# Two-block trunk with windowed pooling, gated layers and stick-breaking attention

A Trainium2 kernel in Tile, and a series of changes to it. Each change is traced through the code, then its result is given.

The kernel works on four chunks of 512 tokens: the generator `stream` yields once per matmul for projections, gates and the `kvq` passes, while the main loop runs attention slots with `front`, `turn` and `gather` and lets `fill` advance the stream between them. Most matmul operands are split into a rounded high part and a remainder, and the tensor engine sums their products in PSUM banks of the tags `psd`, `psl` and `pso`. Queries, keys and value differences go through DRAM scratch tiles; delayed stores are released by `pass_time`, and `marks` tells `begin` when a group of heads may be loaded. In the attention phase `held_in_order` keeps the tensor engine's instructions in program order, while other engines are ordered by data dependences and by the slots of each tag. Each `q` or `k` pass leaves four `finish` closures in `lag`, which transpose its four `row` tiles later and write `qd` or `kd`.

## The inputs

The reference program's inputs, by name, type and shape:

~~~text
x: float32 [1, 2048, 1024]
p: float32 [2, 1, 2048, 256]
a_norm: float32 [1, 1024]
a_w_in: float32 [1, 1024, 2048]
a_w_group: float32 [1, 4, 256, 256]
a_scale: float32 [1, 1024]
a_w_out: float32 [1, 1024, 1024]
kv_norm: float32 [1024]
w_kv: float32 [1024, 2048]
k_norm: float32 [64]
b_norm: float32 [1, 1024]
b_w_in: float32 [1, 1024, 2048]
b_q_norm: float32 [1, 64]
b_w_out: float32 [1, 1024, 1024]
ple_w: float32 [2, 256, 1024]
ple_gate_w: float32 [2, 1024, 1024]
~~~

## The kernel

This version passes the check below.

~~~python
import heapq
from collections import deque
from contextlib import ExitStack
import concourse.bass as bass
import concourse.tile as tile
from concourse import mybir
from concourse._compat import with_exitstack
from concourse.masks import make_identity
F32 = mybir.dt.float32
F32R = mybir.dt.float32r
AF = mybir.ActivationFunctionType
ALU = mybir.AluOpType
AX = mybir.AxisListType
P = 128
D = 1024
S = 2048
KT = D // P
NH = 16
HD = 64
W5 = 512
WB = 256
NSUB = S // W5
EPS = 1e-6
WIN = (2, 4, 8, 16)
HALO = 16
UNITS = 9
LAG_T, LAG_G = 3, 4
def f(ap):
    return ap.bitcast(F32)
@with_exitstack
def trunk_kernel(ctx, tc, x, p, a_norm, wu_t, wz_a, w_group, a_scale, a_w_out, kv_norm, w_kv,
                 k_norm, b_norm, b_w_q, b_w_z, b_q_norm, b_w_out, ple_a, ple_b, gate_a, gate_b, out):
    nc = tc.nc
    V, A, G = nc.vector, nc.scalar, nc.gpsimd
    state = {"solo": True, "boot": True, "hold": False, "turn": 0, "lo": 0, "since": 0, "until": 0, "next": 0}
    class T:
        @staticmethod
        def matmul(*a, **k):
            return held_in_order(nc.tensor.matmul(*a, **k))
        @staticmethod
        def transpose(*a, **k):
            return held_in_order(nc.tensor.transpose(*a, **k))
    def held_in_order(ins):
        return tc.keep_in_program_order(ins) if state["hold"] else ins
    waiting = []
    time = {"now": 0, "seq": 0}
    def after(n, do):
        heapq.heappush(waiting, (time["now"] + n, time["seq"], do))
        time["seq"] += 1
    def store(n, **k):
        after(n, lambda: nc.sync.dma_start(**k))
    def pass_time(n=1):
        time["now"] += n
        while waiting and waiting[0][0] <= time["now"]:
            heapq.heappop(waiting)[2]()
    def timed(gen):
        for _ in gen:
            pass_time()
            yield
    cp = ctx.enter_context(tc.tile_pool(name="cp", bufs=1))
    dram = ctx.enter_context(tc.tile_pool(name="dram", bufs=1, space=bass.MemoryType.DRAM))
    ident = cp.tile([P, P], F32, name="ident")
    make_identity(nc, ident)
    ones = cp.tile([P, 1], F32, name="ones")
    V.memset(ones, 1.0)
    floor = cp.tile([P, W5], F32, name="floor")
    V.memset(floor, 0.0)
    G.affine_select(out=floor[:, W5 - P :], in_=floor[:, W5 - P :], pattern=[[-1, P]], compare_op=ALU.is_gt,
                    fill=1.0, base=0, channel_multiplier=1)
    neghalf = cp.tile([P, 8], F32, name="neghalf")
    V.memset(neghalf, -0.5)
    rcnt = cp.tile([P, 4, HALO], F32, name="rcnt")
    for g, w in enumerate(WIN):
        V.memset(rcnt[:, g, :], 1.0 / w)
        for i in range(w - 1):
            V.memset(rcnt[:, g, i : i + 1], 1.0 / (i + 1))
    g_a = cp.tile([P, KT], F32, name="g_a")
    gains = cp.tile([P, 3 * KT], F32, name="gains")
    g_s, g_b, g_kv = (gains[:, i * KT : (i + 1) * KT] for i in range(3))
    gqk = cp.tile([P, 1], F32, name="gqk")
    gs = cp.tile([P, 2], F32, name="gs")
    halo = [[cp.tile([P, HALO], F32, name=f"halo{o}_{i}") for i in range(2)] for o in range(KT)]
    for o in range(KT):
        V.memset(halo[o][0], 0.0)
    def scratch(name, shape):
        return dram.tile(shape, F32, name=name)
    x2d = [[scratch(f"x2d{s}_{o}", [P, W5]) for o in range(KT)] for s in range(NSUB)]
    zd = [[scratch(f"zd{s}_{o}", [P, W5]) for o in range(KT)] for s in range(NSUB)]
    od = [[scratch(f"od{s}_{o}", [P, 2, W5]) for o in range(KT)] for s in range(NSUB)]
    qd = [[scratch(f"qd{s}_{h}", [2, HD, W5]) for h in range(NH)] for s in range(NSUB)]
    kd = [[scratch(f"kd{s}_{h}", [2, HD, W5]) for h in range(NH)] for s in range(NSUB)]
    vd = [[scratch(f"vd{s}_{b}", [8, P, 4, P]) for b in range(2)] for s in range(NSUB)]
    ve = [[scratch(f"ve{s}_{b}", [4, W5]) for b in range(2)] for s in range(NSUB)]
    pool = ctx.enter_context(tc.tile_pool(name="pool", bufs=2))
    psum = ctx.enter_context(tc.tile_pool(name="psum", bufs=2, space=bass.MemoryType.PSUM))
    def flat(tag, bufs, dt=F32):
        return lambda nm, dt=dt: pool.tile([P, W5], dt, tag=tag, name=nm, bufs=bufs)
    io = flat("io", 4)
    tmp_ = lambda nm: pool.tile([P, HALO + W5], F32, tag="tmp", name=nm, bufs=6)
    tmp = lambda nm: tmp_(nm)[:, 0:W5]
    row = flat("row", 6)
    keyt = flat("kk", 2, F32R)
    valt = flat("vv", 3, F32R)
    qryt = flat("q", 4, F32R)
    ppt = flat("pp", 9)
    pair = lambda nm: pool.tile([P, 2, W5], F32R, tag="act", name=nm, bufs=16)
    t4 = lambda nm: pool.tile([P, 2, W5], F32R, tag="t4", name=nm, bufs=3)
    att = lambda nm: pool.tile([P, 2, W5], F32R, tag="at", name=nm, bufs=3)
    def bank(tag, nm):
        return psum.tile([P, W5], F32, tag=tag, name=nm)
    def dense():
        if not state["solo"]:
            return bank("psd", "psd")
        state["turn"] += 1
        return bank(("psd", "psl", "pso")[state["turn"] % 3], "psd")
    def turned():
        return bank("psa", "pst").rearrange("q (j t) -> q j t", j=4)
    def rsqrt_mean(out_ap, ss, n, tag):
        w = ss.shape[-1]
        ms = pool.tile([P, w], F32, tag=tag + "ms", name="ms")
        G.tensor_scalar(out=ms, in0=ss, scalar1=1.0 / n, scalar2=EPS, op0=ALU.mult, op1=ALU.add)
        G.tensor_tensor(out=out_ap, in0=ms, in1=neghalf[:, 0:w], op=ALU.pow)
    def booted(ins):
        if state["boot"]:
            tc.keep_in_program_order(ins)
    def split(pr, src, lo):
        A.copy(out=pr[:, 0], in_=src)
        lo.tensor_tensor(out=pr[:, 1], in0=src, in1=f(pr[:, 0]), op=ALU.subtract)
    once = {}
    plan = []
    later = []
    wq = {"out": 0, "back": 0, "cap": 1}
    held = deque()
    def put_split(pr, raw, kts, gain):
        if gain is None:
            A.copy(out=pr[:, 0], in_=raw)
            state["lo"] += 1
            (G if state["lo"] % 3 and not state["boot"] else V).tensor_tensor(out=pr[:, 1], in0=raw, in1=f(pr[:, 0]), op=ALU.subtract)
            return
        for i, kt in enumerate(kts):
            g = gain[:, kt : kt + 1]
            booted(A.activation(out=pr[:, 0, i], in_=raw[:, i], func=AF.Identity, scale=g))
            booted(V.scalar_tensor_tensor(out=pr[:, 1, i], in0=raw[:, i], scalar=g, in1=f(pr[:, 0, i]),
                                          op0=ALU.mult, op1=ALU.subtract))
    def unit(key, src, kts, n, gain, keep):
        kk = len(kts)
        pr = pool.tile([P, 2, kk, n], F32R, tag="wpair", name="wpair", bufs=UNITS)
        if key in once:
            nc.sync.dma_start(out=f(pr), in_=once[key])
            return pr, kts
        raw = io("wraw").rearrange("q (k n) -> q k n", k=kk)
        booted(nc.sync.dma_start(out=raw, in_=src[:, kts[0] : kts[-1] + 1]))
        def finish():
            put_split(pr, raw, kts, gain)
            if keep:
                store(70, out=once[key], in_=f(pr))
        if keep:
            once[key] = scratch(f"once{len(once)}", [P, 2, kk, n])
        if state["boot"]:
            later.append(finish)
        else:
            finish()
        return pr, kts
    def pump():
        while wq["out"] < len(plan) and wq["out"] - wq["back"] < wq["cap"]:
            key, src, kts, n, gain, keep = plan[wq["out"]]
            if src is None and (key not in once or wq["out"] < first_chunk):
                return
            held.append(unit(key, src, kts, n, gain, keep))
            wq["out"] += 1
    def take(n):
        pump()
        return [held.popleft() for _ in range(n)]
    def give_back():
        wq["back"] += 1
        pump()
    PAIRS = [(0, 1), (2, 3), (4, 5), (6, 7)]
    def plan_block(nm, src, b, gain=None, keep=False, order=PAIRS):
        for kts in order:
            plan.append(((nm, b, kts), None if src is None else src[b], kts, WB, gain, keep))
    def plan_wide(nm, src, b, gain, keep):
        for kt in range(KT):
            plan.append(((nm, b, kt), src[b], (kt,), W5, gain, keep))
    def plan_kvq(s, b):
        keep = s >= b
        plan_wide("q", b_w_q, b, g_b, keep)
        plan_wide("k", w_kv, b, g_kv, keep)
        plan_wide("v", w_kv, 2 + b, g_kv, keep)
    def plan_group(g):
        plan.append((("wg", g), w_group[g], (0, 1), WB, None, False))
    def plan_post():
        for b in range(4):
            plan_block("bo", b_w_out, b)
        for b in range(4):
            plan_block("bg", gate_b, b)
            plan_block("bl", ple_b, b, order=PAIRS[:1])
    for s in range(NSUB):
        for g in (3, 2, 1, 0):
            if s == 0:
                plan_group(g)
            plan_block("za", wz_a, g, g_a, True)
            plan_block("wf", None, g)
        for b in range(4):
            plan_block("ao", a_w_out, b, keep=True, order=PAIRS[::-1])
        for b in range(4):
            plan_block("ag", gate_a, b, keep=True)
            plan_block("al", ple_a, b, keep=True, order=PAIRS[:1])
        if s:
            plan_kvq(s, 0)
        for b in range(4):
            plan_block("zb", b_w_z, b, g_b, True)
        if not s:
            plan_kvq(s, 0)
        plan_kvq(s, 1)
        if s == 0:
            first_chunk = len(plan)
    for c in range(NSUB):
        plan_post()
    def product(ps, us, acts, c0, back):
        n = len(acts)
        i = 0
        for u, kts in us:
            for e, kt in enumerate(kts):
                hi, lo = (u[:, l, e, c0 : c0 + P] for l in range(2))
                T.matmul(ps, hi, acts[kt][:, 0], start=(i == 0), stop=False)
                yield
                T.matmul(ps, hi, acts[kt][:, 1], start=False, stop=False)
                yield
                i += 1
                T.matmul(ps, lo, acts[kt][:, 0], start=False, stop=(i == n))
                if back and e == len(kts) - 1:
                    give_back()
                yield
    def product2(pss, us, acts):
        n = sum(len(kts) for _, kts in us)
        i = [0, 0]
        for part, back in ((us[:-1], False), (us[-1:], True)):
            for k in range(2):
                for u, kts in part:
                    for e, kt in enumerate(kts):
                        hi, lo = (u[:, l, e, k * P : k * P + P] for l in range(2))
                        T.matmul(pss[k], hi, acts[kt][:, 0], start=(i[k] == 0), stop=False)
                        yield
                        T.matmul(pss[k], hi, acts[kt][:, 1], start=False, stop=False)
                        yield
                        i[k] += 1
                        T.matmul(pss[k], lo, acts[kt][:, 0], start=False, stop=(i[k] == n))
                        yield
        for _ in us:
            give_back()
    maps = {}
    def fold_load(g):
        raws = {}
        for h in range(2):
            for c in range(2):
                raws[c, h] = io("uraw")
                nc.sync.dma_start(out=raws[c, h], in_=wu_t[2 * g + c, :, h * W5 : (h + 1) * W5])
        fold_split(g, raws)
    def fold_split(g, raws):
        parts = maps[g] = {}
        for h in range(2):
            for c in range(2):
                hi, lo = ppt("uh", F32R), ppt("ul", F32R)
                booted(A.copy(out=hi, in_=raws[c, h]))
                booted(V.tensor_tensor(out=lo, in0=raws[c, h], in1=f(hi), op=ALU.subtract))
                parts[c, h] = (hi, lo)
    def fold(g):
        parts = maps.pop(g)
        (wg, _), = take(1)
        for kts in PAIRS:
            ps = dense().rearrange("q (e n) -> q e n", e=2)
            for e, kt in enumerate(kts):
                ks = slice(kt % 4 * P, kt % 4 * P + P)
                for c in range(2):
                    for l, r in ((0, 0), (1, 0), (0, 1)):
                        T.matmul(ps[:, e], parts[c, kt // 4][l][:, ks], wg[:, r, c],
                                 start=(c == 0 and l == r), stop=(c == 1 and r == 1))
                        yield
            pr = pool.tile([P, 2, 2, WB], F32R, tag="wpair", name="wpair", bufs=UNITS)
            for e, kt in enumerate(kts):
                gn = g_a[:, kt : kt + 1]
                booted(A.activation(out=pr[:, 0, e], in_=ps[:, e], func=AF.Identity, scale=gn))
                booted(V.scalar_tensor_tensor(out=pr[:, 1, e], in0=ps[:, e], scalar=gn, in1=f(pr[:, 0, e]),
                                              op0=ALU.mult, op1=ALU.subtract))
            assert plan[wq["out"]][0] == ("wf", g, kts) and wq["out"] - wq["back"] < UNITS
            held.append((pr, kts))
            wq["out"] += 1
            d = once["wf", g, kts] = scratch(f"wf{g}_{kts[0]}", [P, 2, 2, WB])
            store(60, out=d, in_=f(pr))
        give_back()
    def bcast(r, nm):
        ps = turned()
        for j in range(4):
            T.transpose(ps[:, j, :], r[:, j : j + 1].to_broadcast([P, P]), ident)
        rb = pool.tile([P, W5], F32, tag="rb", name="rb" + nm, bufs=2)
        A.copy(out=rb, in_=ps.rearrange("q j t -> q (j t)"))
        return rb
    def token_norm(total, nm):
        ps = turned()
        for j in range(4):
            T.matmul(ps[:, 0, j : j + 1], total[:, j * P : (j + 1) * P], ones, start=True, stop=True)
        return rooted(ps, nm)
    def rooted(ps, nm):
        ss = pool.tile([P, 4], F32, tag="ss" + nm, name="ss")
        A.copy(out=ss, in_=ps[:, 0, 0:4])
        r = pool.tile([P, 4], F32, tag="r" + nm, name="r")
        rsqrt_mean(r, ss, D, nm)
        return r
    def gather_squares(ck, nm, o, src):
        if o == 0:
            ck[nm] = pool.tile([P, W5], F32, tag="acc", name="acc", bufs=1)
            A.activation(out=ck[nm], in_=src, func=AF.Square)
            return
        sq = tmp("sq")
        A.activation(out=sq, in_=src, func=AF.Square)
        G.tensor_tensor(out=ck[nm], in0=ck[nm], in1=sq, op=ALU.add)
    chunk = [{} for _ in range(NSUB)]
    first_x, first_u = [], {}
    def load_first():
        two = [t4("u0") for _ in range(2)]
        for h in range(2):
            for c in range(2):
                first_u[c, h] = f(two[h])[:, c]
                ins = (nc.scalar if c else nc.sync).dma_start(out=first_u[c, h],
                                                             in_=wu_t[6 + c, :, h * W5 : (h + 1) * W5])
                if not c:
                    booted(ins)
            if h == 0:
                pump()
        nc.scalar.dma_start(out=g_a, in_=a_norm)
        for o in range(KT):
            xin = (qryt, ppt, keyt, valt)[(0, 2, 0, 3, 0, 2, 0, 3)[o]]("xin", F32)
            ins = (nc.scalar if o == 1 else nc.sync).dma_start(out=xin, in_=x[o * P : (o + 1) * P, 0:W5])
            if o != 1:
                booted(ins)
            first_x.append(xin)
            if o in (3, 5, 7):
                wq["cap"] += 1
                pump()
        wq["cap"] = UNITS
        pump()
    def cast_first(os):
        for o in os:
            pr = pair("xp")
            booted(A.copy(out=pr[:, 0], in_=first_x[o]))
            booted(V.tensor_tensor(out=pr[:, 1], in0=first_x[o], in1=f(pr[:, 0]), op=ALU.subtract))
            chunk[0].setdefault("x", []).append(pr)
    def square_first(i):
        if i == 0:
            chunk[0]["sums"] = turned()
        sq = tmp("sq")
        booted(A.activation(out=sq, in_=first_x[i], func=AF.Square))
        for j in range(4):
            T.matmul(chunk[0]["sums"][:, 0, j : j + 1], sq[:, j * P : (j + 1) * P], ones,
                     start=(i + j == 0), stop=(i == KT - 1 and j == 3))
    def root_first():
        chunk[0]["r1"] = rooted(chunk[0].pop("sums"), "x")
    def norm_first():
        chunk[0]["rb1"] = bcast(chunk[0].pop("r1"), "x")
    def warm():
        ps = bank("pso", "warm")
        for _ in range(3):
            T.matmul(ps, ident, floor, start=True, stop=True)
    def boot():
        state["hold"] = True
        load_first()
        warm()
        later.pop(0)()
        fold_split(3, first_u)
        run = fold(3)
        def folds(n):
            for _ in range(n):
                next(run, None)
        cast_first(range(4))
        folds(13)
        later.pop(0)()
        cast_first((4, 5))
        later.pop(0)()
        cast_first((6, 7))
        later.pop(0)()
        later.pop(0)()
        folds(36)
        for dst, v in ((g_s, a_scale), (g_b, b_norm), (g_kv, kv_norm), (gs[:, 0:1], k_norm), (gs[:, 1:2], b_q_norm)):
            nc.sync.dma_start(out=dst, in_=v)
        booted(V.scalar_tensor_tensor(out=gqk, in0=gs[:, 1:2], scalar=HD ** -0.5, in1=gs[:, 0:1],
                                      op0=ALU.mult, op1=ALU.mult))
    def prep(s):
        ck = chunk[s]
        ck["x"] = []
        for o in range(KT):
            xin = io("xin")
            nc.sync.dma_start(out=xin, in_=x[o * P : (o + 1) * P, s * W5 : (s + 1) * W5])
            pr = pair("xp")
            split(pr, xin, G)
            ck["x"].append(pr)
            gather_squares(ck, "acc1", o, xin)
            yield
        r = token_norm(ck["acc1"], "x")
        yield
        ck["rb1"] = bcast(r, "x")
        yield
    def silu(ps, rb):
        zr, sg = tmp("zr"), tmp("sg")
        V.tensor_tensor(out=zr, in0=ps, in1=rb, op=ALU.mult)
        A.activation(out=sg, in_=zr, func=AF.Sigmoid)
        G.tensor_tensor(out=zr, in0=zr, in1=sg, op=ALU.mult)
        return zr
    def pooled(s, o, ps, zr):
        ck, g = chunk[s], o // 2
        win = WIN[g]
        ub, us = tmp_("ub"), tmp_("us")
        G.tensor_copy(out=ub[:, 0:HALO], in_=halo[o][s % 2])
        V.tensor_tensor(out=ub[:, HALO:], in0=ps, in1=ck["rb1"], op=ALU.mult)
        G.tensor_copy(out=halo[o][(s + 1) % 2], in_=ub[:, W5 : W5 + HALO])
        cur, lo, sh = ub, 0, 1
        while sh < win:
            lo += sh
            n = HALO + W5 - sh
            V.tensor_tensor(out=us[:, lo:][:, ::-1], in0=cur[:, lo:][:, ::-1], in1=cur[:, lo - sh : n][:, ::-1],
                            op=ALU.add)
            cur, sh = us, sh * 2
        if s == 0:
            t0 = pool.tile([P, HALO], F32, tag="t0", name="t0")
            V.tensor_tensor(out=t0, in0=us[:, HALO : 2 * HALO], in1=rcnt[:, g], op=ALU.mult)
        po = us[:, HALO:]
        V.scalar_tensor_tensor(out=po, in0=po, scalar=1.0 / win, in1=ub[:, HALO:], op0=ALU.mult, op1=ALU.subtract)
        if s == 0:
            V.tensor_tensor(out=po[:, 0:HALO], in0=t0, in1=ub[:, HALO : 2 * HALO], op=ALU.subtract)
        V.scalar_tensor_tensor(out=po, in0=po, scalar=g_s[:, o : o + 1], in1=zr, op0=ALU.mult, op1=ALU.mult)
        pr = pair("mp")
        split(pr, po, G if o > 1 else V)
        ck["m"][o] = pr
    def hooked(gen, hooks):
        for n, _ in enumerate(gen):
            for h in hooks.get(n, ()):
                h()
            yield
    def mixer_first():
        ck = chunk[0]
        ck["m"] = {}
        us = take(4)
        pss = [dense(), dense()]
        yield from product(pss[0], us, ck["x"], 0, 0)
        hooks = {15 + 3 * i: [lambda i=i: square_first(i)] for i in range(3)}
        yield from hooked(product(pss[1], us, ck["x"], P, 1), hooks)
        us = take(4)
        zs = []
        hooks = {3 * i: [lambda i=i: square_first(3 + i)] for i in range(5)}
        hooks[12] += [root_first] + later
        later.clear()
        hooks |= {21: [norm_first], 22: [lambda: zs.extend(silu(ps, ck["rb1"]) for ps in pss)]}
        for k in range(2):
            ps = dense()
            yield from hooked(product(ps, us, ck["x"], k * P, k), {} if k else hooks)
            pooled(0, 6 + k, ps, zs[k])
        state["boot"] = state["hold"] = False
        fold_load(2)
        while later:
            later.pop(0)()
    def mixer(s):
        ck = chunk[s]
        if s == 0:
            yield from mixer_first()
        else:
            ck["m"] = {}
        for g in (3, 2, 1, 0)[s == 0 :]:
            if s == 0:
                yield from fold(g)
            us, zs = take(4), []
            for k in range(2):
                ps = dense()
                yield from product(ps, us, ck["x"], k * P, k)
                zs.append(silu(ps, ck["rb1"]))
            if s == 0 and g:
                fold_load(g - 1)
            us = take(4)
            for k in range(2):
                ps = dense()
                yield from product(ps, us, ck["x"], k * P, k)
                pooled(s, 2 * g + k, ps, zs[k])
    def out_steps(acts, residual):
        res, ahead = [], deque()
        def request(o):
            if o < KT:
                xr = io("xr")
                nc.sync.dma_start(out=xr, in_=residual(o))
                ahead.append(xr)
        request(0)
        request(1)
        for b in range(4):
            us = take(4)
            pss = [dense(), dense()] if b == 0 else []
            if pss:
                yield from product2(pss, us, acts)
            for k in range(2):
                if pss:
                    ps = pss[k]
                else:
                    ps = dense()
                    yield from product(ps, us, acts, k * P, k)
                xr = ahead.popleft()
                request(2 * b + k + 2)
                V.tensor_tensor(out=xr, in0=ps, in1=xr, op=ALU.add)
                pr = pair("x1")
                split(pr, xr, V if k else G)
                res.append(pr)
        return res
    def load_ple(l, c):
        ple = []
        for k in range(2):
            pin = io("pin")
            nc.sync.dma_start(out=pin, in_=p[l, k * P : (k + 1) * P, c * W5 : (c + 1) * W5])
            pr = pair("ple")
            split(pr, pin, V)
            ple.append(pr)
        return ple
    def gate_steps(x1, ple, put, ahead=lambda: None):
        for b in range(4):
            us, ul = take(4), take(1)
            if b == 1:
                ahead()
            pss = [dense(), dense()] if b == 0 else []
            if pss:
                yield from product2(pss, us, x1)
            for k in range(2):
                o = 2 * b + k
                xj = tmp("xj")
                G.tensor_tensor(out=xj, in0=f(x1[o][:, 0]), in1=f(x1[o][:, 1]), op=ALU.add)
                if pss:
                    ps = pss[k]
                else:
                    ps = dense()
                    yield from product(ps, us, x1, k * P, k)
                sg = tmp("sg")
                A.activation(out=sg, in_=ps, func=AF.Sigmoid)
                pl = dense()
                yield from product(pl, ul, ple, k * P, k)
                V.tensor_tensor(out=sg, in0=pl, in1=sg, op=ALU.mult)
                V.tensor_tensor(out=sg, in0=sg, in1=xj, op=ALU.add)
                put(o, sg)
    lag = []
    STEPS = []
    for j in (0, 2):
        STEPS += [(j, kt) for kt in range(4)]
        STEPS += [(j + i, kt + 4 * (1 - i)) for kt in range(4) for i in (1, 0)]
        STEPS += [(j + 1, kt) for kt in range(4, KT)]
    def kvq(s, kind, b):
        ck = chunk[s]
        us = take(KT)
        banks, early = {}, []
        for j, kt in STEPS:
            tk = slice(j * P, (j + 1) * P)
            if kt == 0:
                banks[j] = dense()
            u = us[kt][0]
            for xh, wh in ((0, 0), (1, 0), (0, 1)):
                T.matmul(banks[j], ck["x2"][kt][:, xh, tk], u[:, wh, 0], start=(kt == 0 and xh == wh),
                         stop=(kt == KT - 1 and wh == 1))
                if j == 3 and wh:
                    give_back()
                yield
            calm = state["solo"] or 7 <= state["since"] <= state["until"] - 3
            if lag and calm and time["now"] >= max(state["next"], lag[0][0]):
                lag.pop(0)[1]()
                state["next"] = time["now"] + 9
            if kt < KT - 1:
                continue
            done = [(j, banks.pop(j))]
            if "r2" not in ck:
                qs = row("qs")
                A.copy(out=qs, in_=done[0][1])
                early.append((j, qs))
                if j == 0:
                    continue
                ck["r2"] = token_norm(ck["acc2"], "y")
                done = early
            if kind == "v" and j == 3:
                while lag:
                    lag.pop(0)[1]()
            for i, ps in done:
                rj = ck["r2"][:, i : i + 1]
                (valued if kind == "v" else keyed)(s, kind, b, i, ps, rj)
    def valued(s, kind, b, j, ps, rj):
        vr = row("vr")
        A.activation(out=vr, in_=ps, func=AF.Identity, scale=rj)
        vs = tmp("vs")
        before = chunk[s].get("vr") if j else None
        def shift():
            for lo, hi in ((0, 112), (112, P - 1)):
                nc.sync.dma_start(out=vs[lo + 1 : hi + 1], in_=vr[lo:hi])
            if j:
                nc.sync.dma_start(out=vs[0:1], in_=before[P - 1 : P])
            elif s:
                nc.sync.dma_start(out=vs[0:1], in_=ve[s - 1][b][3:4])
            nc.sync.dma_start(out=ve[s][b][j : j + 1], in_=vr[P - 1 : P])
        if not (s or j):
            V.memset(vs[0:1], 0.0)
        chunk[s]["vr"] = vr
        after(12, shift)
        after(40, lambda: differences(s, b, j, vr, vs))
    def differences(s, b, j, vr, vs):
        G.tensor_tensor(out=vs, in0=vs, in1=vr, op=ALU.subtract)
        vs = vs.rearrange("q (h d) -> q h d", d=HD)
        vv = t4("vv").rearrange("q l (h d) -> q (l h d)", d=HD).rearrange("q (h l d) -> q h l d", l=2, d=HD)
        A.copy(out=vv[:, :, 0, :], in_=vs)
        V.tensor_tensor(out=vv[:, :, 1, :], in0=vs, in1=f(vv[:, :, 0, :]), op=ALU.subtract)
        store(16, out=vd[s][b][:, :, j, :].rearrange("h q n -> q h n"),
              in_=f(vv).rearrange("q h e d -> q h (e d)"))
    def keyed(s, kind, b, j, ps, rj):
        qs = row("qs")
        q8 = qs.rearrange("q (h d) -> q h d", d=HD)
        A.activation(out=qs, in_=ps, func=AF.Identity, scale=rj)
        sq = tmp("sqq")
        A.activation(out=sq, in_=qs, func=AF.Square)
        ss = pool.tile([P, 8], F32, tag="ssq", name="ssq")
        V.tensor_reduce(out=ss, in_=sq.rearrange("q (h d) -> q h d", d=HD), op=ALU.add, axis=AX.X)
        rq = pool.tile([P, 8], F32, tag="rq", name="rq")
        rsqrt_mean(rq, ss, HD, "q")
        V.tensor_tensor(out=q8, in0=q8, in1=rq.unsqueeze(2).to_broadcast([P, 8, HD]), op=ALU.mult)
        rows = chunk[s].setdefault((kind, b), [])
        rows.append(qs)
        if j < 3:
            return
        def finish(m):
            pt = turned()
            for i in range(4):
                T.transpose(pt[:, i, :], rows[i][:, m * P : (m + 1) * P], ident)
            pt = pt.rearrange("q j t -> q (j t)")
            hl = t4("hl")
            if kind == "k":
                split(hl, pt, V)
            else:
                A.activation(out=hl[:, 0], in_=pt, func=AF.Identity, scale=gqk)
                V.scalar_tensor_tensor(out=hl[:, 1], in0=pt, scalar=gqk, in1=f(hl[:, 0]),
                                       op0=ALU.mult, op1=ALU.subtract)
            for e in range(2):
                store(18, out=(kd if kind == "k" else qd)[s][8 * b + 2 * m + e].rearrange("l d n -> d l n"),
                      in_=f(hl)[e * HD : (e + 1) * HD])
        for m in range(4):
            lag.append((time["now"] + 28, lambda m=m: finish(m)))
    def every(gen, n, side):
        i = 0
        for _ in gen:
            i += 1
            if i % n == 0:
                next(side, None)
            yield
    def put_x2(s):
        ck = chunk[s]
        ck["x2"] = []
        def put(o, t):
            store(12, out=x2d[s][o], in_=t)
            pr = pair("x2")
            split(pr, t, V)
            ck["x2"].append(pr)
            gather_squares(ck, "acc2", o, t)
        return put
    def gate_z(s):
        ck = chunk[s]
        def put(o, zr):
            sg = tmp("sg")
            A.activation(out=sg, in_=zr, func=AF.Sigmoid)
            G.tensor_tensor(out=zr, in0=zr, in1=sg, op=ALU.mult)
            store(20, out=zd[s][o], in_=zr)
        first = []
        if "r2" in ck:
            ck["rb2"] = bcast(ck["r2"], "y")
        else:
            us = take(4)
            pss = [dense(), dense()]
            yield from product2(pss, us, ck["x2"])
            for k in range(2):
                zr = row("zr")
                A.copy(out=zr, in_=pss[k])
                first.append(zr)
            ck["r2"] = token_norm(ck["acc2"], "y")
        for b in range(1 if first else 0, 4):
            us = take(4)
            for k in range(2):
                o = 2 * b + k
                ps = dense()
                for i, _ in enumerate(product(ps, us, ck["x2"], k * P, k)):
                    if first and o == 2 and i == 20:
                        ck["rb2"] = bcast(ck["r2"], "y")
                    if first and o in (2, 3) and i == 21:
                        zr = first[o - 2]
                        V.tensor_tensor(out=zr, in0=zr, in1=ck["rb2"], op=ALU.mult)
                        put(o - 2, zr)
                    yield
                zr = tmp("zr")
                V.tensor_tensor(out=zr, in0=ps, in1=ck["rb2"], op=ALU.mult)
                put(o, zr)
    marks = set()
    def first_part(s):
        ck = chunk[s]
        yield from mixer(s)
        x1 = yield from out_steps(ck["m"], lambda o: x[o * P : (o + 1) * P, s * W5 : (s + 1) * W5])
        ple = load_ple(0, s)
        yield from gate_steps(x1, ple, put_x2(s))
        ck["side"] = prep(s + 1) if s + 1 < NSUB else iter(())
        if not s:
            yield from every(gate_z(s), 48, ck["side"])
        for kind in "qkv":
            yield from every(kvq(s, kind, 0), 48, ck["side"])
        after(60, lambda: marks.add((s, 0)))
        if s:
            yield from every(gate_z(s), 48, ck["side"])
    def second_part(s):
        ck = chunk[s]
        for kind in "qkv":
            if kind == "v" and s + 1 == NSUB:
                load_heads(0, KT)
            yield from every(kvq(s, kind, 1), 96, ck["side"])
        for _ in ck["side"]:
            pass
        after(60, lambda: marks.add((s, 1)))
    heads = {}
    def load_heads(c, n):
        og = heads.setdefault(c, [])
        for h2 in range(len(og), n):
            pr = last.get("pair") if (c, h2) == (NSUB - 1, KT - 1) else None
            if pr is None:
                pr = pair("og")
                nc.sync.dma_start(out=f(pr), in_=od[c][h2])
            og.append(pr)
    def post(c):
        load_heads(c, KT)
        x3 = yield from out_steps(heads[c], lambda o: x2d[c][o])
        ple = load_ple(1, c)
        ahead = (lambda: load_heads(c + 1, 6)) if c + 2 < NSUB else lambda: None
        yield from gate_steps(x3, ple, lambda o, t: store(
            14, out=out[o * P : (o + 1) * P, c * W5 : (c + 1) * W5], in_=t), ahead)
    def stream():
        yield from first_part(0)
        for c in range(NSUB):
            yield from second_part(c)
            if c < NSUB - 1:
                yield from first_part(c + 1)
        for c in range(NSUB - 1):
            yield from post(c)
    kept = []
    def keep(key, src, kts):
        raw = io("kraw").rearrange("q (k n) -> q k n", k=2)
        nc.sync.dma_start(out=raw, in_=src[:, kts[0] : kts[-1] + 1])
        pr = t4("kp").rearrange("q l (k n) -> q l k n", k=2)
        put_split(pr, raw, kts, None)
        d = scratch(f"once{len(once)}", [P, 2, 2, WB])
        store(44, out=d, in_=f(pr))
        once[key] = d
    for b in range(4):
        for kts in PAIRS:
            kept.append((("bo", b, kts), b_w_out[b], kts))
            kept.append((("bg", b, kts), gate_b[b], kts))
        kept.append((("bl", b, PAIRS[0]), ple_b[b], PAIRS[0]))
    def load_q(c, h):
        qa, qb = qryt("qa"), qryt("qb")
        nc.sync.dma_start(out=f(qa), in_=qd[c][h].rearrange("l d n -> (l d) n"))
        left = [0, 1]
        def swap():
            while left:
                l = left.pop()
                A.copy(out=qb[(1 - l) * HD : (2 - l) * HD], in_=qa[l * HD : (l + 1) * HD])
        after(14, swap)
        return qa, qb, swap
    def load_k(kc, h):
        kk = keyt("kk")
        nc.sync.dma_start(out=f(kk), in_=kd[kc][h].rearrange("l d n -> (l d) n"))
        return kk
    def load_v(kc, h):
        vv = valt("vv").rearrange("q (k n) -> q k n", k=4)
        nc.sync.dma_start(out=f(vv), in_=vd[kc][h // 8][h % 8])
        return vv
    def load_ends(c, b):
        en = pool.tile([P, 4, 4], F32, tag="en", name="en")
        for j in range(4):
            nc.sync.dma_start(out=en[:, :, j], in_=ve[c][b][j].rearrange("(m q) -> q m", q=P))
        return en
    last = {}
    ends = {}
    def front(st, j):
        w = (j + 1) * P if st["diag"] else W5
        r0 = W5 - w
        ps = bank("psl", "psl")
        qs = slice(j * P, (j + 1) * P)
        (qa, qb, swap), kk = st["q"], st["k"]
        swap()
        T.matmul(ps[:, :w], qa[:, qs], kk[:, :w], start=True, stop=False)
        T.matmul(ps[:, :w], qb[:, qs], kk[:, :w], start=False, stop=True)
        pp = ppt("pp")
        A.activation(out=pp[:, r0:], in_=ps[:, :w], func=AF.Sigmoid, scale=-1.0)
        def scan():
            least = floor[:, r0:][:, ::-1] if st["diag"] else floor[:, 0:1].to_broadcast([P, w])
            V.tensor_tensor_scan(out=pp[:, r0:][:, ::-1], data0=pp[:, r0:][:, ::-1], data1=least,
                                 initial=1.0 if st["diag"] else st["carry"][j], op0=ALU.mult, op1=ALU.max)
            st["carry"][j] = pp[:, r0 : r0 + 1]
            st["a"].append((pp, r0))
        return scan
    def turn(st, kt):
        j0 = kt if st["diag"] else 0
        pt = bank("psa", "psa")
        for j in range(j0, 4):
            pp, r0 = st["a"][j]
            T.transpose(pt[:, j * P : (j + 1) * P], pp[:, r0 + kt * P : r0 + (kt + 1) * P], ident)
        at = att("at")
        cs = slice(j0 * P, W5)
        A.copy(out=at[:, 0, cs], in_=pt[:, cs])
        st["at"][kt] = at
        return lambda: V.tensor_tensor(out=at[:, 1, cs], in0=pt[:, cs], in1=f(at[:, 0, cs]), op=ALU.subtract)
    def gather(st, kt):
        cs = slice((kt if st["diag"] else 0) * P, W5)
        if st["diag"] and kt == 0:
            st["o"].append(bank("pso", "pso"))
        if st["last"] and kt == 1 and st["h"] % 2:
            st["zt"] = io("zt")
            nc.sync.dma_start(out=st["zt"], in_=zd[st["c"]][st["h"] // 2])
        po, at, vv = st["o"][0], st["at"].pop(kt), st["v"]
        T.matmul(po[:, cs], vv[:, kt, :], at[:, 0, cs], start=(st["diag"] and kt == 0), stop=False)
        T.matmul(po[:, cs], vv[:, kt, :], at[:, 1, cs], start=False, stop=(st["last"] and kt == 3))
        if st["last"] and kt == 3:
            half, os, c, h2 = st["h"] % 2, st["os"], st["c"], st["h"] // 2
            mine, other = slice(half * HD, (half + 1) * HD), slice((1 - half) * HD, (2 - half) * HD)
            A.copy(out=os[mine], in_=po[other])
            V.tensor_tensor(out=os[mine], in0=po[mine], in1=os[mine], op=ALU.add)
            if half:
                gated(c, h2, os, st["zt"])
    def gated(c, h2, os, zt):
        for j in range(4):
            js = slice(j * P, (j + 1) * P)
            A.activation(out=os[:, js], in_=os[:, js], func=AF.Identity, bias=ends[c, h2 // 4][:, h2 % 4, j : j + 1])
        G.tensor_tensor(out=os, in0=os, in1=zt, op=ALU.mult)
        pr = t4("op")
        split(pr, os, G)
        if (c, h2) == (NSUB - 1, KT - 1):
            last["pair"] = pr
        else:
            store(20, out=od[c][h2], in_=f(pr))
    slots = [(c, h, kc) for c in range(NSUB) for h in range(NH) for kc in range(c, -1, -1)]
    active, head = {}, {}
    run = timed(stream())
    def until(mark):
        while mark not in marks:
            next(run)
    def begin(i):
        c, h, kc = slots[i]
        until((c, h // 8))
        if kc == c:
            if h % 8 == 0:
                ends[c, h // 8] = load_ends(c, h // 8)
            os = head["os"] if h % 2 else pool.tile([P, W5], F32, tag="os", name="os", bufs=2)
            head.clear()
            head.update(q=load_q(c, h), carry=[None] * 4, o=[], os=os)
        active[i] = dict(head, c=c, h=h, k=load_k(kc, h), diag=kc == c, last=kc == 0, a=[], at={})
    def begin_v(i):
        c, h, kc = slots[i]
        active[i]["v"] = load_v(kc, h)
    def rate(i):
        c = slots[min(i, len(slots) - 1)][0]
        parts = 66 + (0, 0, -8, -5.5)[c]
        return (parts * 24.0) / (64 * (c + 1) - (5 if c < NSUB - 1 else 0))
    boot()
    until((0, 0))
    state["solo"], state["hold"] = False, True
    begin(0)
    for _ in range(44):
        next(run)
    owed = 0.0
    count = 0
    def fill(share):
        nonlocal owed, count
        owed += share
        state["since"], state["until"] = 0, int(owed)
        while owed >= 1.0:
            state["since"] += 1
            next(run, None)
            owed -= 1.0
            count += 1
            if count % 54 == 0 and kept and (1, 1) in marks:
                keep(*kept.pop(0))
    for n in range(2 * len(slots) + LAG_G + 1):
        i, j = divmod(n, 2)
        i2, j2 = divmod(n - LAG_T, 2)
        i3, j3 = divmod(n - LAG_G, 2)
        both = lambda h: (2 * h, 2 * h + 1)
        if 0 <= i3 < len(slots):
            for kt in both(j3):
                gather(active[i3], kt)
            if j3:
                active.pop(i3)
        lows = [turn(active[i2], kt) for kt in both(j2)] if 0 <= i2 < len(slots) else []
        scans = []
        if i < len(slots):
            if j == 0 and i + 1 < len(slots):
                begin(i + 1)
            elif j == 0:
                load_heads(NSUB - 1, 6)
            scans = [front(active[i], jj) for jj in both(j)]
        if j2 == 1 and -1 <= i2 < len(slots) - 1:
            begin_v(i2 + 1)
        for do in lows + scans:
            do()
        fill(2 * rate(i))
    for _ in run:
        pass
    pass_time(100)
    load_heads(NSUB - 1, KT)
    state["solo"], state["hold"] = True, False
    for _ in timed(post(NSUB - 1)):
        pass
    pass_time(100)
    assert not kept and wq["out"] == len(plan)
_OUTS = [((1024, 2048), 'float32')]
def _laid_out(inputs):
    import numpy as np
    def blocks(w, n):
        k, cols = w.shape
        return w.reshape(k // 128, 128, cols // n, n).transpose(2, 1, 0, 3)
    def column(v):
        return v.reshape(-1, 128).T
    a = {k: np.asarray(v) for k, v in inputs.items()}
    a_in, b_in = a["a_w_in"][0], a["b_w_in"][0]
    group = a["a_w_group"][0]
    return {
        "x": a["x"][0].T,
        "p": a["p"][:, 0].transpose(0, 2, 1),
        "a_norm": column(a["a_norm"][0]),
        "wu_t": a_in[:, :1024].T.reshape(8, 128, 1024),
        "wz_a": blocks(a_in[:, 1024:], 256),
        "a_w_group": np.concatenate([blocks(g, 256) for g in group]),
        "a_scale": column(a["a_scale"][0]),
        "a_w_out": blocks(a["a_w_out"][0], 256),
        "kv_norm": column(a["kv_norm"]),
        "w_kv": blocks(a["w_kv"], 512),
        "k_norm": column(np.tile(a["k_norm"], 2)),
        "b_norm": column(a["b_norm"][0]),
        "b_w_q": blocks(b_in[:, :1024], 512),
        "b_w_z": blocks(b_in[:, 1024:], 256),
        "b_q_norm": column(np.tile(a["b_q_norm"][0], 2)),
        "b_w_out": blocks(a["b_w_out"][0], 256),
        "ple_a": blocks(a["ple_w"][0], 256),
        "ple_b": blocks(a["ple_w"][1], 256),
        "gate_a": blocks(a["ple_gate_w"][0], 256),
        "gate_b": blocks(a["ple_gate_w"][1], 256),
    }
def kernel(**inputs):
    import numpy as _np
    import concourse.bacc as _bacc
    import concourse.tile as _tile
    from concourse import mybir as _mybir
    from concourse.bass_utils import run_bass_kernel_spmd as _run
    nc = _bacc.Bacc("TRN2", target_bir_lowering=False, num_devices=1)
    arrays, args = {}, []
    for name, a in _laid_out(inputs).items():
        a = _np.ascontiguousarray(a)
        arrays[f"in_{name}_dram"] = a
        args.append(nc.dram_tensor(f"in_{name}_dram", a.shape, _mybir.dt.from_np(a.dtype), kind="ExternalInput").ap())
    for i, (shape, dtype) in enumerate(_OUTS):
        dt = _mybir.dt.from_np(_np.dtype(dtype))
        args.append(nc.dram_tensor(f"out_{i}_dram", shape, dt, kind="ExternalOutput").ap())
    with _tile.TileContext(nc, schedule_with_timeline_sim=True) as tc:
        trunk_kernel(tc, *args)
    r = _run(nc, [arrays], core_ids=[0])
    got = tuple(r.results[0][f"out_{i}_dram"] for i in range(len(_OUTS)))
    return _np.ascontiguousarray(got[0].T)[None]
~~~

## The check

Each version is built for the chip and then run in the instruction-level simulator with its race detector on. The run must end, and the outputs must be finite and agree with the reference within bounds. A version can fail by a data race (a PSUM bank conflict among them), a semaphore race, a deadlock, NaN or inf, wrong values, a read of memory that it has not written, or a refusal by the build. The simulator fills memory that was never written with NaN and refuses most reads of bytes that still belong to an earlier tile. Tile gives a tile its slot at its first write; tiles of one tag take their slots in the order in which the code first writes them, while other ready work may be reordered; a deadlock over slots is found when the kernel is built.

## Change 1, to the kernel above

~~~diff
--- before.py
+++ after.py
@@ -32,7 +32,7 @@
                  k_norm, b_norm, b_w_q, b_w_z, b_q_norm, b_w_out, ple_a, ple_b, gate_a, gate_b, out):
     nc = tc.nc
     V, A, G = nc.vector, nc.scalar, nc.gpsimd
-    state = {"solo": True, "boot": True, "hold": False, "turn": 0, "lo": 0, "since": 0, "until": 0, "next": 0}
+    state = {"solo": True, "boot": True, "hold": False, "turn": 0, "lo": 0}
     class T:
         @staticmethod
         def matmul(*a, **k):
@@ -559,10 +559,8 @@
                 if j == 3 and wh:
                     give_back()
                 yield
-            calm = state["solo"] or 7 <= state["since"] <= state["until"] - 3
-            if lag and calm and time["now"] >= max(state["next"], lag[0][0]):
-                lag.pop(0)[1]()
-                state["next"] = time["now"] + 9
+            if lag and (j, kt) in ((1, 2), (1, 6), (2, 2), (3, 1)):
+                lag.pop(0)()
             if kt < KT - 1:
                 continue
             done = [(j, banks.pop(j))]
@@ -574,9 +572,6 @@
                     continue
                 ck["r2"] = token_norm(ck["acc2"], "y")
                 done = early
-            if kind == "v" and j == 3:
-                while lag:
-                    lag.pop(0)[1]()
             for i, ps in done:
                 rj = ck["r2"][:, i : i + 1]
                 (valued if kind == "v" else keyed)(s, kind, b, i, ps, rj)
@@ -637,7 +632,7 @@
                 store(18, out=(kd if kind == "k" else qd)[s][8 * b + 2 * m + e].rearrange("l d n -> d l n"),
                       in_=f(hl)[e * HD : (e + 1) * HD])
         for m in range(4):
-            lag.append((time["now"] + 28, lambda m=m: finish(m)))
+            lag.append(lambda m=m: finish(m))
     def every(gen, n, side):
         i = 0
         for _ in gen:
@@ -868,9 +863,7 @@
     def fill(share):
         nonlocal owed, count
         owed += share
-        state["since"], state["until"] = 0, int(owed)
         while owed >= 1.0:
-            state["since"] += 1
             next(run, None)
             owed -= 1.0
             count += 1
~~~

The change replaces the time-gated draining of `lag` in `kvq` with one pop at each of four fixed `STEPS`, stores bare closures in `lag`, and removes the flush in the `v` pass. Two things are to be checked: whether all four `finish` closures of a `q` or `k` pass run before `row` needs their slots, and whether every `kd` and `qd` store precedes the loads that its mark admits.

`STEPS` has 32 entries of three matmuls. Counted from 0, (1, 2) is entry 8, (1, 6) is 14, (2, 2) is 18 and (3, 1) is 22. A `q` or `k` pass appends its four closures after entry 31, so the following pass calls all four by entry 22; a `v` pass appends none. `row` has six slots: the earlier pass holds four, and the next one writes its first two tiles after entries 11 and 15. The seventh tile is written after entry 27. By then the transposes of all four closures stand earlier in the tensor engine's program order and wait for `keyed` work emitted before them and for a `psa` bank that no later matmul must free, so a slot comes free without help from anything later in that order.

The last `k` closure runs 69 yields into the `v` pass. `store(18, ...)` emits its transfers at yield 87, the pass ends at 96, and the mark comes 60 yields after that. The `q` closures end a pass earlier. `begin` calls `until` first, so every `load_q` and `load_k` is emitted after the store it reads and depends on it through the scratch tile.

Verdict: it passes the check.

Result: the version passed the check.

## Change 2, to the kernel above

~~~diff
--- before.py
+++ after.py
@@ -559,7 +559,7 @@
                 if j == 3 and wh:
                     give_back()
                 yield
-            calm = state["solo"] or 7 <= state["since"] <= state["until"] - 3
+            calm = state["solo"] or 8 <= state["since"] <= state["until"] - 4
             if lag and calm and time["now"] >= max(state["next"], lag[0][0]):
                 lag.pop(0)[1]()
                 state["next"] = time["now"] + 9
@@ -574,9 +574,6 @@
                     continue
                 ck["r2"] = token_norm(ck["acc2"], "y")
                 done = early
-            if kind == "v" and j == 3:
-                while lag:
-                    lag.pop(0)[1]()
             for i, ps in done:
                 rj = ck["r2"][:, i : i + 1]
                 (valued if kind == "v" else keyed)(s, kind, b, i, ps, rj)
~~~

The change narrows the `calm` window in `kvq` by one step at each end and removes the flush of `lag` in the last step of the `v` pass. Two things are to be checked: whether every `finish` still runs and stores `kd` and `qd` before `load_k` and `load_q` read them, and whether `row` slots are released before later `qs` and `vr` tiles need them.

Number the calls of `next(run)` from the start of `second_part(0)`. That part takes 288 calls and each later chunk 1584, so the passes of `second_part(3)` end at 4848, 4944 and 5040. Before the first `fill` lie 104 calls. The fills of c = 0, 1 and 2 sum to 4795.85, so those of c = 3 start at call 4900, with 11.34 each: 12, 11, 11 calls, repeating.

The four `q` closures are due at 4876, and `calm` is tested at calls 4879, 4882 and so on. Calls 4879 and 4894 release two. From 4900 the window is empty in a fill of 11 and is `since` 8 in one of 12: calls 4907, 4941, 4975, 5009. Only 4975 is a test, and it takes the third `q` closure. No `kvq` follows the `v` pass, so no `k` closure ever runs. The mark (3, 1) is added regardless, and `load_k` reads `kd[3][8]`, which nothing wrote.

Uncalled closures emit no transposes, so the `k` tiles reuse two `row` slots beside the four of `q`; `row` blocks nothing.

Verdict: it produces NaN or inf.

Result: the version produced NaN or inf.

~~~text
NonfiniteError: kd3_8_349 has 65536 nan elements, 100%
~~~

## Change 3, to the kernel above

~~~diff
--- before.py
+++ after.py
@@ -840,6 +840,7 @@
     def until(mark):
         while mark not in marks:
             next(run)
+    queries = {}
     def begin(i):
         c, h, kc = slots[i]
         until((c, h // 8))
@@ -848,7 +849,7 @@
                 ends[c, h // 8] = load_ends(c, h // 8)
             os = head["os"] if h % 2 else pool.tile([P, W5], F32, tag="os", name="os", bufs=2)
             head.clear()
-            head.update(q=load_q(c, h), carry=[None] * 4, o=[], os=os)
+            head.update(q=queries.pop((c, h), None) or load_q(c, h), carry=[None] * 4, o=[], os=os)
         active[i] = dict(head, c=c, h=h, k=load_k(kc, h), diag=kc == c, last=kc == 0, a=[], at={})
     def begin_v(i):
         c, h, kc = slots[i]
@@ -861,8 +862,10 @@
     until((0, 0))
     state["solo"], state["hold"] = False, True
     begin(0)
-    for _ in range(44):
+    for i in range(44):
         next(run)
+        if i == 24:
+            active[0]["q"][2]()
     owed = 0.0
     count = 0
     def fill(share):
@@ -894,6 +897,11 @@
             elif j == 0:
                 load_heads(NSUB - 1, 6)
             scans = [front(active[i], jj) for jj in both(j)]
+            st = active[i]
+            if st["diag"] and j == 0 and st["h"] % 8 < 7 and st["c"]:
+                queries[st["c"], st["h"] + 1] = load_q(st["c"], st["h"] + 1)
+            if j and i + 1 < len(slots):
+                active[i + 1]["q"][2]()
         if j2 == 1 and -1 <= i2 < len(slots) - 1:
             begin_v(i2 + 1)
         for do in lows + scans:
~~~

The change loads the next head's queries during the diagonal slot through `queries`, and calls `swap` ahead of the `front` that needs it. Two things are to be checked: whether the four `q` slots suffice, with `qa` and `qb` written in an order that lets older tiles be released, and whether `qd` for the prefetched head is stored before its early `load_q`.

`load_q` writes `qa` at once and `qb` at the first `swap`. At the diagonal slot of head h with j = 0, `front` has already called that head's `swap`, and only then is `qa` of head h + 1 loaded. Its `swap` runs from `after(14, swap)`, from the call with j = 1 on `active[i + 1]`, or from `front`; whichever comes first empties `left`, and the others do nothing. So `qb` of h + 1 is written before `qa` of h + 2, which waits for the next diagonal `front`. Two heads need four slots, and the tag has four. The tiles of h - 1 are read only by copies and matmuls already emitted, so their release depends on nothing later.

The test `st["h"] % 8 < 7` keeps h + 1 in the same group of eight as h. `begin` has passed `until((c, h // 8))` for that group, and the mark comes 60 yields after a `v` pass whose flush stores within 18. `st["c"]` restricts the load to heads of two or more slots, so `begin` pops the entry in a later slot, where `queries` already holds it.

Verdict: it passes the check.

Result: the version passed the check.

## Change 4, to the kernel above

~~~diff
--- before.py
+++ after.py
@@ -574,9 +574,6 @@
                     continue
                 ck["r2"] = token_norm(ck["acc2"], "y")
                 done = early
-            if kind == "v" and j == 3:
-                while lag:
-                    lag.pop(0)[1]()
             for i, ps in done:
                 rj = ck["r2"][:, i : i + 1]
                 (valued if kind == "v" else keyed)(s, kind, b, i, ps, rj)
@@ -868,9 +865,7 @@
     def fill(share):
         nonlocal owed, count
         owed += share
-        state["since"], state["until"] = 0, int(owed)
         while owed >= 1.0:
-            state["since"] += 1
             next(run, None)
             owed -= 1.0
             count += 1
~~~

The change removes the flush of `lag` in the `v` pass and the lines in `fill` that update `state["since"]` and `state["until"]`, leaving the `calm` test as it is. Two things are to be checked: whether `calm` can still become true once `state["solo"]` is False, and whether every `finish` writes `kd` and `qd` before attention loads them.

`calm` is `state["solo"] or 7 <= state["since"] <= state["until"] - 3`. No line writes `since` or `until` any more, so both stay 0 and the comparison is False. `solo` becomes False once `until((0, 0))` returns, 60 yields into `second_part(0)`, and turns True again only for the last `post`, which runs no `kvq`. The closures of `first_part(0)` leave `lag` while `solo` still holds; after that the pop in `kvq` never executes, and the flush that would have emptied the list is deleted too.

The `q` pass of `second_part(0)` appends four closures for heads 8 to 15, and its m = 0 is what would store `qd[0][8]`. It is never called. `after(60, lambda: marks.add((s, 1)))` does not look at `lag`, so the mark (0, 1) appears. `begin` for head 8 passes `until` and calls `load_q(0, 8)` ahead of `load_k`. The transfer copies a scratch tile that nothing wrote, and every element is NaN. `kd[0][8]` is equally unwritten but is loaded second.

Verdict: it produces NaN or inf.

Result: the version produced NaN or inf.

~~~text
NonfiniteError: qd0_8_237 has 65536 nan elements, 100%
~~~

## Change 5, to the kernel above

~~~diff
--- before.py
+++ after.py
@@ -744,9 +744,8 @@
         nc.sync.dma_start(out=raw, in_=src[:, kts[0] : kts[-1] + 1])
         pr = t4("kp").rearrange("q l (k n) -> q l k n", k=2)
         put_split(pr, raw, kts, None)
-        d = scratch(f"once{len(once)}", [P, 2, 2, WB])
+        d = once[key] = scratch(f"once{len(once)}", [P, 2, 2, WB])
         store(44, out=d, in_=f(pr))
-        once[key] = d
     for b in range(4):
         for kts in PAIRS:
             kept.append((("bo", b, kts), b_w_out[b], kts))
@@ -759,8 +758,7 @@
         def swap():
             while left:
                 l = left.pop()
-                A.copy(out=qb[(1 - l) * HD : (2 - l) * HD], in_=qa[l * HD : (l + 1) * HD])
-        after(14, swap)
+                tc.keep_in_program_order(A.copy(out=qb[(1 - l) * HD : (2 - l) * HD], in_=qa[l * HD : (l + 1) * HD]))
         return qa, qb, swap
     def load_k(kc, h):
         kk = keyt("kk")
~~~

The change registers `once[key]` before the `store` call in `keep`, drops the timed `swap` from `load_q`, and keeps the `swap` copies in program order. Two things are to be checked: whether every `qb` is fully written before `front` multiplies with it and without a cyclic wait, and whether a `unit` load of `once[key]` always follows the delayed store.

`front` calls `swap()` ahead of its two matmuls, and the loop over `left` copies both halves of `qa` into `qb`, so the matmul with `qb` depends on both copies. A kept copy waits for the load of `qa`, emitted in `begin`, and for a `q` slot. With c = 0 each head has one slot, and `begin(i + 1)` loads the next `qa` before `front` writes the present `qb`. The four slots then hold `qa` and `qb` of head h - 1, `qa` of h and `qa` of h + 1. `qb` of h waits for the tiles of h - 1, whose matmuls were all emitted in the two iterations before. With c above 0 the present `qb` is written in an earlier slot. Every wait points back in program order.

In `keep`, `len(once)` is evaluated before the key is inserted, and `store` only pushes onto the heap, so no load falls between the two lines. The 36 kept entries start after the mark (1, 1), one per 54 calls, and each is stored 44 yields later, the last near call 3874. The first `post` begins after call 5040, and `pump` runs at most nine units ahead.

Verdict: it passes the check.

Result: the version passed the check.

## Change 6, to the kernel above

~~~diff
--- before.py
+++ after.py
@@ -559,7 +559,7 @@
                 if j == 3 and wh:
                     give_back()
                 yield
-            calm = state["solo"] or 7 <= state["since"] <= state["until"] - 3
+            calm = state["solo"] or 8 <= state["since"] <= state["until"] - 4
             if lag and calm and time["now"] >= max(state["next"], lag[0][0]):
                 lag.pop(0)[1]()
                 state["next"] = time["now"] + 9
~~~

The change narrows the `calm` window in `kvq` by one step at each end, so that `finish` closures leave `lag` in fewer places, and keeps the flush in the `v` pass. Two things are to be checked: whether `finish` runs early enough to release `row` slots for later `qs` and `vr` tiles, and whether the `kd` and `qd` stores precede the loads that `marks` admits.

Number the calls of `next(run)` from the start of `second_part(0)`: 104 precede the first `fill`, the fills of c = 0 to 2 sum to 4795.85, and those of c = 3 start at call 4900 as 12, 11, 11 calls. The `k` pass of `second_part(3)`, calls 4849 to 4944, tests `calm` at 4879, 4882 and so on once the `q` closures are due. Calls 4879 and 4894 pass. From 4900 the window is empty in a fill of 11 and is `since` 8 in one of 12: calls 4907 and 4941, where no test falls. Two `q` closures remain.

Six `row` slots hold four `q` tiles and the `k` tiles j = 0, 1; their last transposes come in the `v` pass. The `k` tile `qs` of j = 2 waits for a slot and keeps its `psd` bank, while j = 3 holds the other. The first `v` matmul needs a third bank, and `held_in_order` puts it before those transposes. The circle is closed.

The flush stores 18 yields on, ahead of the mark at 60, so the second place holds.

Verdict: it deadlocks.

Result: the version deadlocked.

~~~text
DeadlockException: Deadlock detected!
Tile qa_20448 (needed by I-20450, InstDMACopy from kernel.py::757) is waiting for a slot of tag 'q' of pool 'pool' (bufs=4); all of that tag's slots are held by qa_19478, qa_19960, qb_19479, qb_19961.
Tile qs_19753 (needed by I-19754, InstActivation from kernel.py::612) is waiting for a slot of tag 'row' of pool 'pool' (bufs=6); all of that tag's slots are held by qs_19141, qs_19198, qs_19323, qs_19390, qs_19555, qs_19588.
Tile vv_20079 (needed by I-20080, InstDMACopy from kernel.py::771) is waiting for a slot of tag 'vv' (without tag= or offset=, a tile's tag is its name) of pool 'pool' (bufs=3); all of that tag's slots are held by vv_19733, vv_19880, vv_19975.
[cut]
~~~
